# A change to a kernel

A Trainium2 kernel in Tile for eight cores. Each change is traced through the code before it is run; then its result is given, and at the end why.

## The inputs

From the reference program:

~~~python
D_MODEL = 1024
BATCH = 1
SEQ = 256
DEPTH = 2
EPS = 1e-6
HEAD_DIM = 64
ATT_HEADS = 4
ATT_WIDTH = ATT_HEADS * HEAD_DIM
DILATED_PATTERNS = ((128, 1), (512, 4), (2048, 16))
ATT_BLOCK = 128
REL_BUCKETS = 32
REL_MAX_DISTANCE = 2048
GLA_HEADS = 4
GLA_DK = 64
GLA_DV = 128
GLA_RANK = 16
GLA_TAU = 16.0
GLA_CHUNK = 64
CONV_CH = 256
CONV_WIDTH = 3
MIX_WIDTH = ATT_WIDTH + GLA_HEADS * GLA_DV + CONV_CH
SPLIT_SIZES = (ATT_WIDTH, ATT_WIDTH, ATT_WIDTH,
               GLA_HEADS * GLA_DK, GLA_HEADS * GLA_DK,
               GLA_HEADS * GLA_DV, GLA_HEADS * GLA_DV,
               GLA_RANK,
               CONV_CH, CONV_CH, CONV_CH)
IN_COLS = 3 * ATT_WIDTH + 2 * GLA_HEADS * GLA_DK + 2 * GLA_HEADS * GLA_DV + GLA_RANK + 3 * CONV_CH
FFN_DENSE = 2816
N_EXPERTS = 8
TOP_K = 2
FFN_EXPERT = 3584
N_DENSE = (DEPTH + 1) // 2
N_MOE = DEPTH // 2
kernel_name = "hybrid_dilated_gla_shortconv_moe"
_drawn_inputs = setup_float32
def setup_float32(seed: int = 0) -> dict:
    key = jax.random.key(0)
    ks = jax.random.split(key, 20)
    f32 = jnp.float32
    def nrm(k, shape, fan_in):
        return jax.random.normal(k, shape, f32) * fan_in ** -0.5
    def gain(k, shape):
        return 1.0 + 0.02 * jax.random.normal(k, shape, f32)
    return {
        "x": jax.random.normal(ks[0], (BATCH, SEQ, D_MODEL), f32),
        "w_mix_in": nrm(ks[1], (DEPTH, D_MODEL, IN_COLS), D_MODEL),
        "w_mix_out": nrm(ks[2], (DEPTH, MIX_WIDTH, D_MODEL), MIX_WIDTH),
        "g_mix": gain(ks[3], (DEPTH, D_MODEL)),
        "rel_bias": 0.2 * jax.random.normal(ks[4], (REL_BUCKETS, ATT_HEADS), f32),
        "gla_w_gate": nrm(ks[5], (DEPTH, GLA_RANK, GLA_HEADS * GLA_DK), GLA_RANK),
        "gla_b_gate": 0.1 * jax.random.normal(ks[6], (DEPTH, GLA_HEADS * GLA_DK), f32),
        "gla_g_norm": gain(ks[7], (DEPTH, GLA_DV)),
        "conv_w": nrm(ks[8], (DEPTH, CONV_WIDTH, CONV_CH), CONV_WIDTH),
        "g_ffn": gain(ks[9], (DEPTH, D_MODEL)),
        "ffn_w1": nrm(ks[10], (N_DENSE, D_MODEL, FFN_DENSE), D_MODEL),
        "ffn_w3": nrm(ks[11], (N_DENSE, D_MODEL, FFN_DENSE), D_MODEL),
        "ffn_w2": nrm(ks[12], (N_DENSE, FFN_DENSE, D_MODEL), FFN_DENSE),
        "moe_router": nrm(ks[13], (N_MOE, D_MODEL, N_EXPERTS), D_MODEL),
        "moe_w1": nrm(ks[14], (N_MOE, N_EXPERTS, D_MODEL, FFN_EXPERT), D_MODEL),
        "moe_w3": nrm(ks[15], (N_MOE, N_EXPERTS, D_MODEL, FFN_EXPERT), D_MODEL),
        "moe_w2": nrm(ks[16], (N_MOE, N_EXPERTS, FFN_EXPERT, D_MODEL), FFN_EXPERT),
        "g_final": gain(ks[17], (D_MODEL,)),
    }
def setup_float32(seed=0):
    import zlib
    import numpy as np
    out = dict(_drawn_inputs(seed))
    spreads = {}
    factors = {}
    for name, (base, spread) in spreads.items():
        noise = np.random.default_rng([zlib.crc32(name.encode()), seed]).standard_normal(out[name].shape)
        drawn = base * np.exp(spread * noise) if base else spread * noise
        out[name] = __import__('jax').numpy.asarray(drawn.astype(out[name].dtype))
    for name, factor in factors.items():
        out[name] = (out[name] * factor).astype(out[name].dtype)
    return out
def setup_inputs():
    return {k: jnp.asarray(v).astype(jnp.bfloat16) for k, v in setup_float32(0).items()}
~~~

## The kernel

This version passes the check below.

~~~python
import contextlib
import math
import numpy as np
import concourse.bass as bass
from concourse import mybir
F32 = mybir.dt.float32
F16 = mybir.dt.float16
BF = mybir.dt.bfloat16
ACT = mybir.ActivationFunctionType
ALU = mybir.AluOpType
AX = mybir.AxisListType
ENG = mybir.EngineType
GROUP = [list(range(8))]
EPS = 1e-6
CAP = 96
REST = 160
RING = 28
FALLBACK = False
WARM = 6
N_START = 5
N_FFN = 10
N_MIX = 18
MESH = ("core_a", "core_b", "hbm")
PAIR = ("core_a", "core_b")
def input_shard_spec():
    return {
        "w_mix_out": (None, None, MESH),
        "rel_bias": (None, PAIR),
        "gla_w_gate": (None, None, PAIR),
        "gla_b_gate": (None, PAIR),
        "conv_w": (None, None, PAIR),
        "g_ffn": (None, MESH),
        "g_final": (MESH,),
        "ffn_w1": (None, None, MESH),
        "ffn_w3": (None, None, MESH),
        "ffn_w2": (None, MESH, None),
        "moe_router": (None, MESH, None),
        "moe_w1": (None, MESH, None, None),
        "moe_w3": (None, MESH, None, None),
        "moe_w2": (None, MESH, None, None),
    }
def _bucket(d):
    max_exact = 16
    if d < max_exact:
        return d
    r = np.float32(np.log(np.float32(d) / np.float32(max_exact))) / np.float32(math.log(2048 / max_exact))
    return min(max_exact + int(np.float32(r) * np.float32(16)), 31)
def _tables():
    onehot = np.zeros((32, 384), np.float16)
    lnm = np.full((1, 384), -1e30, np.float32)
    for u in range(384):
        d = 255 - u
        if d < 0:
            continue
        m = (1 if d <= 128 else 0) + (1 if d % 4 == 0 else 0) + (1 if d % 16 == 0 else 0)
        if m:
            onehot[_bucket(d), u] = 1
            lnm[0, u] = math.log(m)
    s, t = np.arange(128)[:, None], np.arange(256)[None, :]
    half = np.concatenate([np.eye(128), s < t[:, :128], s <= t % 128], axis=1).astype(np.float16)
    flip = np.eye(128, dtype=np.float32)[::-1].copy()
    return onehot, lnm, half, flip
def kernel(tc, ins, outs):
    nc = tc.nc
    V, A, P, T, S = nc.vector, nc.scalar, nc.gpsimd, nc.tensor, nc.sync
    onehot_np, lnm_np, half_np, flip_np = _tables()
    with contextlib.ExitStack() as st:
        sb = st.enter_context(tc.sbuf_pool(name="sb", bufs=1))
        mw = st.enter_context(tc.sbuf_pool(name="mw", bufs=RING))
        ps = st.enter_context(tc.psum_pool(name="ps", bufs=8))
        st.enter_context(tc.manual_schedule(engines={ENG.PE, ENG.SP, ENG.Activation, ENG.DVE}))
        def tile(name, shape, dt=F32, bufs=1):
            return sb.tile(shape, dt, name=name, tag=name, bufs=bufs)
        def big(dt=F16):
            return sb.tile([128, 2048], dt, name="big", tag="big", bufs=4)
        def big8():
            return big().rearrange("p (r t) -> p r t", r=8)
        def tmp(n=256, p=128):
            return sb.tile([128, 258], F32, name="tmp", tag="tmp", bufs=12)[0:p, 0:n]
        def ring(k):
            return mw.tile([128, 2048], BF, name="w", tag="w").rearrange("p (k f) -> p k f", k=k)
        def bank(dt=F32):
            return ps.tile([128, 512 if dt == F32 else 1024], dt, name="bank", tag="bank", bufs=8)
        def act(out, in_, func, bias=0.0, scale=1.0):
            return A.activation(out=out, in_=in_, func=func, bias=bias, scale=scale)
        def ts(out, in0, s1, op0, s2=None, op1=None, eng=V):
            if op1 is None:
                return eng.tensor_scalar(out=out, in0=in0, scalar1=s1, scalar2=None, op0=op0)
            return eng.tensor_scalar(out=out, in0=in0, scalar1=s1, scalar2=s2, op0=op0, op1=op1)
        def tt(out, in0, in1, op, eng=V):
            return eng.tensor_tensor(out=out, in0=in0, in1=in1, op=op)
        def stt(out, in0, scalar, in1, op0, op1, eng=V):
            return eng.scalar_tensor_tensor(out=out, in0=in0, scalar=scalar, in1=in1, op0=op0, op1=op1)
        def const(name, arr, dt, q=A):
            t = tile(name, list(arr.shape), dt)
            q.dma_start(out=t[:], in_=nc.inline_tensor(arr, name="tab_" + name)[:, :])
            return t
        def xbuf(name, shape, dt=F16):
            t = tile(name, shape, dt)
            shared.append(t[:])
            return t[:]
        shared = []
        mg = hr2 = xbuf("xa", [128, 8, 256])
        hTb = hr = xbuf("xb", [128, 8, 256])
        recv = xbuf("xc", [128, 8, 256])
        yr2 = recv[0:80]
        sall = xbuf("sall", [8, 256], F32)
        la = xbuf("la", [128, 8, 18], F32)
        yr = xbuf("yr", [CAP, 8, 128])
        sa = xbuf("sa", [128, 8, 2], F32)
        cc = st.enter_context(tc.collective(replica_groups=GROUP, shared_outs=shared, sems=12))
        sems = list(cc.sems)
        A.preload_act_table_set("natural_log_exp_and_others")
        x_rows = big(BF).rearrange("p (t d) -> p t d", t=2)
        xin = ins["x"][0].rearrange("(t p) d -> p t d", p=128)
        for t in range(2):
            S.dma_start(out=x_rows[:, t, :], in_=xin[:, t, :])
        gm_b = tile("gm_b", [128, 8], BF)
        rb_b = tile("rb_b", [32, 1], BF)
        vec_b = tile("vec_b", [128, 40], BF)
        vec = tile("vec", [128, 40], F32)
        wg = tile("wg", [128, 2, 64], BF)
        with nc.allow_non_contiguous_dma(reason="small vectors"):
            A.dma_start(out=gm_b[:], in_=ins["g_mix"][0].rearrange("(k p) -> p k", p=128))
            half = const("half", half_np, F16)
            onehot = const("onehot", onehot_np, F16)
            A.dma_start(out=rb_b[:], in_=ins["rel_bias"][:, :])
            lnm = const("lnm", lnm_np, F32)
        vec2_b = tile("vec2_b", [128, 40], BF)
        vec2 = tile("vec2", [128, 40], F32)
        def small(col, n, src, p0=0, p1=128):
            vec_b_ = vec_b if 10 <= col < 20 else vec2_b
            with nc.allow_non_contiguous_dma(reason="small vectors"):
                S.dma_start(out=vec_b_[p0:p1, col : col + n], in_=src)
        ident, strict, causal = half[:, 0:128], half[:, 128:256], half[:, 256:512]
        pid = S.partition_id()
        j = S.snap(pid // 2)
        par = S.snap(pid % 2)
        offs = {}
        vpid = V.partition_id()
        vpar = V.snap(vpid % 2, min_val=0, max_val=1)
        def load_mix_in(l, gate=None, between=()):
            w = tile("wmix", [128, 8, 400], BF)
            wi = ins["w_mix_in"][l].rearrange("(k p) f -> p k f", p=128)
            for dst, even, odd, n in (
                (0, 768 + 64 * j, 64 * j, 64),
                (64, 2304, 2304, 16),
                (80, 1024 + 64 * j, 256 + 64 * j, 64),
                (144, 1792 + 128 * j, 2320 + 64 * j, 64),
                (208, 1856 + 128 * j, 2832 + 64 * j, 64),
                (272, 1280 + 128 * j, 512 + 64 * j, 64),
                (336, 1344 + 128 * j, 2576 + 64 * j, 64),
            ):
                if n == 16:
                    col = even
                else:
                    key = dst
                    if key not in offs:
                        offs[key] = nc.s_assert_within(S.snap(even * (1 - par) + odd * par), 0, 3024, skip_runtime_bounds_check_because="a column offset of w_mix_in for some core")
                    col = offs[key]
                load(w[:, :, dst : dst + n], wi[:, :, bass.ds(col, n)], gate)
                if dst in between:
                    between[dst]()
            return w
        def load_mix_out(l, gate=None):
            w = tile("wout", [128, 8, 128], BF)
            src = ins["w_mix_out"][l]
            load(w[:, 0:8:2], src[256:768, :].rearrange("(r p) d -> p r d", p=128), gate)
            load(w[0:64, 1:8:2], src[0:256, :].rearrange("(r p) d -> p r d", p=64), gate)
            load(w[64:128, 1:8:2], src[768:1024, :].rearrange("(r p) d -> p r d", p=64), gate)
            return w
        def load(dst, src, gate=None):
            d = S.dma_start(out=dst, in_=src)
            if gate is not None:
                tc.add_manual_dep(
                    d.ins, gate.ins.name,
                    mybir.DependencyInfo(mybir.DependencyClass.Sync, mybir.DependencyReason.DATA),
                    reason="paced load",
                )
        def moe_loads():
            while True:
                for g in range(14):
                    f = slice(256 * g, 256 * g + 256)
                    for name in ("moe_w1", "moe_w3"):
                        t = ring(8)
                        yield t, ins[name][0, 0][:, f].rearrange("(k p) f -> p k f", p=128)
                    t = ring(2)
                    yield t, ins["moe_w2"][0, 0][f, :].rearrange("(k p) f -> p k f", p=128)
        moe_iter = moe_loads()
        units = []
        halves = []
        def prefetch(n, gate=None):
            for _ in range(n):
                if not halves:
                    if len(units) == 42:
                        return
                    t, src = next(moe_iter)
                    units.append(t)
                    h = t.shape[1] // 2
                    halves.extend([(t[:, 0:h], src[:, 0:h]), (t[:, h:], src[:, h:])])
                load(*halves.pop(0), gate)
        V.memset(vec_b[:], 0.0)
        V.memset(vec2_b[:], 0.0)
        ones16 = tile("ones16", [128, 512], F16)
        V.memset(ones16[:], 1.0)
        eps = tile("eps", [128, 1])
        V.memset(eps[:], EPS)
        onesb = tile("onesb", [128, 128], BF)
        V.memset(onesb[:], 1.0)
        onesf = tile("onesf", [128, 128], F32)
        V.memset(onesf[:], 1.0)
        def warm(n):
            b = bank()
            for _ in range(n):
                T.matmul(b[:], lhsT=ones16[:, 0:128], rhs=ones16[:], start=True, stop=True)
        warm(8)
        identb = tile("identb", [128, 128], BF)
        V.tensor_copy(identb[:], ident)
        rb16 = tile("rb16", [32, 1], F16)
        V.tensor_copy(rb16[:], rb_b[:])
        brow = bank()
        T.matmul(brow[0:1, 0:384], lhsT=rb16[:], rhs=onehot[:], start=True, stop=True)
        brow_s = tile("brow_s", [1, 384])
        tt(brow_s[:], brow[0:1, 0:384], lnm[:], ALU.add)
        gm = tile("gm", [128, 8])
        V.tensor_copy(gm[:], gm_b[:])
        bscr = nc.dram_tensor("bias_rows", [1, 384], F32)
        bh = tmp()
        def smalls_a():
            small(10, 2, ins["gla_b_gate"].rearrange("l p -> p l"), 0, 64)
            S.dma_start(out=wg[64:80], in_=ins["gla_w_gate"].rearrange("l r c -> r l c"))
        def smalls_b():
            S.dma_start(out=bscr[:, :], in_=brow_s[:])
            small(12, 2, ins["gla_g_norm"].rearrange("l p -> p l"))
            small(14, 6, ins["conv_w"].rearrange("l w p -> p (l w)"), 64, 128)
            S.dma_start(out=flip[:], in_=nc.inline_tensor(flip_np, name="tab_flip")[:, :])
        def bias_rows():
            S.dma_start(out=bh, in_=bass.AP(bscr, 0, [[1, 128], [1, 256]]))
        flip = tile("flip", [128, 128])
        wm = [load_mix_in(0, between={80: smalls_a, 208: smalls_b, 336: bias_rows}), None]
        junk = tile("junk", [128, 1024], BF)
        ssx = tile("ssx", [128, 2])
        for t in range(2):
            A.activation(out=junk[:], in_=x_rows[:, t, :], func=ACT.Square, accum_out=ssx[:, t : t + 1])
        rx = tile("rx", [128, 2])
        act(rx[:], ssx[:], ACT.Ln, bias=eps[:], scale=1.0 / 1024)
        act(rx[:], rx[:], ACT.Exp, scale=-0.5)
        hT0 = big8()
        for k in range(8):
            tp = bank(BF)
            for t in range(2):
                T.transpose(tp[:, 128 * t : 128 * t + 128], x_rows[:, t, 128 * k : 128 * k + 128], identb[:])
            if k % 2 == 0:
                ts(hT0[:, k, :], tp[:, 0:256], gm[:, k : k + 1], ALU.mult)
            else:
                act(hT0[:, k, :], tp[:, 0:256], ACT.Copy, scale=gm[:, k : k + 1])
        xob = tile("xob", [128, 2, 128], BF)
        V.tensor_copy(xob[:], x_rows[:, :, bass.ds(128 * vpid, 128)])
        tpx = bank(BF)
        for t in range(2):
            T.transpose(tpx[:, 128 * t : 128 * t + 128], xob[:, t, :], identb[:])
        xT = tile("xT", [128, 256])
        V.tensor_copy(xT[:], tpx[:, 0:256])
        xTg = tile("xTg", [128, 256])
        dgs = [tmp(128), tmp(128)]
        for t in range(2):
            ts(dgs[t], ident, rx[:, t : t + 1], ALU.mult)
        rbc0 = tmp()
        wdiag = tile("wdiag", [128, 2, 3, 64], F16)
        wg8 = tile("wg8", [128, 2, 64], F16)
        bias = tile("bias", [128, 256])
        def rstd0():
            rb = bank()
            for t in range(2):
                T.matmul(rb[:, 128 * t : 128 * t + 128], lhsT=onesf[:], rhs=dgs[t], start=True, stop=True)
            V.tensor_copy(rbc0, rb[:, 0:256])
            V.tensor_copy(vec[:], vec_b[:])
            ts(wg8[64:80], wg[64:80], 8.0, ALU.mult)
            return rbc0
        def diag0():
            for l in range(2):
                for i in range(3):
                    c = 14 + 3 * l + i
                    ts(wdiag[64:128, l, i, :], half[64:128, 64:128], vec[64:128, c : c + 1], ALU.mult, eng=P)
        def bias0():
            diag0()
            bflip = bank()
            T.matmul(bflip[:, 0:256], lhsT=flip[:], rhs=bh, start=True, stop=True)
            act(bias[:], bflip[:, 0:256], ACT.Copy)
        wo = [load_mix_out(0), None]
        small(8, 2, ins["g_ffn"].rearrange("l p -> p l"))
        small(20, 1, ins["g_mix"][1, bass.ds(128 * pid, 128)].rearrange("(p o) -> p o", o=1))
        small(21, 1, ins["g_final"].rearrange("(p o) -> p o", o=1))
        small(24, 8, ins["moe_router"][0])
        fw = {}
        for name in ("ffn_w1", "ffn_w3"):
            for h in range(2):
                t = mw.tile([128, 2048], BF, name="w", tag="w")[:, 0:1408].rearrange("p (k f) -> p k f", k=4)
                load(t, ins[name][0, 512 * h : 512 * h + 512, :].rearrange("(k p) f -> p k f", p=128))
                fw[name, h] = t
        fw2 = [ring(2), ring(2)]
        load(fw2[0], ins["ffn_w2"][0, 0:256, :].rearrange("(k p) f -> p k f", p=128))
        load(fw2[1][0:96, 0, :], ins["ffn_w2"][0, 256:352, :])
        prefetch(N_START)
        def gather(pairs):
            got = []
            for d, src_, pat in pairs:
                sem = sems.pop(0)
                got.append((sem, cc.remote_dma_broadcast_einops(d, src_, remote_sem=sem, repeat=pat), d))
            for sem, inc, d in got:
                cc.wait_inc(sem, inc, acquire=[d])
        def alltoall(dst, src_):
            sem = sems.pop(0)
            inc = cc.remote_dma_broadcast_einops(dst, src_, remote_sem=sem, rearrange="R p S f -> S p R f")
            cc.wait_inc(sem, inc, acquire=[dst])
        def mix(l, hT, rstd, rcol, extra=None):
            w = wm[l]
            def proj(c0, m, p0=0):
                b = bank()
                for k in range(8):
                    T.matmul(b[p0 : p0 + m, 0:256], lhsT=w[:, k, c0 : c0 + m], rhs=hT[:, k, :], start=(k == 0), stop=(k == 7))
                return b
            def evac(out, src, scale=1.0):
                n = out.shape[0]
                p0 = out.start_partition()
                stt(out, src, scale, rbc[p0 : p0 + n, :], ALU.mult, ALU.mult)
            G = slice(0, 64)
            C = slice(64, 128)
            bg = vec[G, 10 + l : 11 + l]
            up = tile("up", [128, 258], F16)
            P.memset(up[C, 0:2], 0.0)
            if l:
                rbc = rstd()
            pq = proj(0, 80)
            if not l:
                rbc = rstd()
            qa = tile("qa", [80, 256], F16)
            evac(qa[:], pq[0:80, 0:256], scale=0.125)
            pk = proj(80, 64)
            zb = bank()
            T.matmul(zb[G, 0:256], lhsT=wg8[64:80, l, :], rhs=qa[64:80, :], start=True, stop=True)
            az, ez, lz, mz, cum, dd = (tmp() for _ in range(6))
            act(az[G], zb[G, 0:256], ACT.Abs, bias=bg)
            act(ez[G], az[G], ACT.Exp, scale=-1.0)
            act(lz[G], ez[G], ACT.Ln, bias=1.0)
            ka = tile("ka", [64, 256], F16)
            evac(ka[:], pk[G, 0:256])
            ts(mz[G], zb[G, 0:256], bg, ALU.add, 0.0, ALU.min)
            pc = proj(144, 128)
            sb_ = bank()
            T.matmul(sb_[:, 0:256], lhsT=qa[G, 128:256], rhs=ka[:, 0:256], start=True, stop=True)
            T.matmul(sb_[:, 256:384], lhsT=qa[G, 0:128], rhs=ka[:, 0:128], start=True, stop=True)
            c_sb = tile("c_sb", [128, 256], F32)
            evac(c_sb[:], pc[:, 0:256])
            vb = []
            for t in range(2):
                b = bank()
                for k in range(8):
                    T.matmul(
                        b[:, 0:128], lhsT=hT[:, k, 128 * t : 128 * t + 128], rhs=w[:, k, 272:400], start=(k == 0), stop=(k == 7)
                    )
                vb.append(b)
            if extra is not None:
                extra()
            pv = proj(336, 64, 64)
            warm(4)
            V.tensor_tensor_scan(out=cum[G], data0=mz[G], data1=lz[G], initial=0.0, op0=ALU.add, op1=ALU.subtract)
            e2 = tmp()
            act(e2, c_sb[:], ACT.Exp, scale=-1.0)
            act(e2, e2, ACT.Ln, bias=1.0)
            act(e2, e2, ACT.Exp, scale=-1.0)
            mid = cum[G, 63:256:128]
            tt(
                dd[G].rearrange("p (b t) -> p b t", b=2),
                cum[G].rearrange("p (b t) -> p b t", b=2),
                mid.unsqueeze(2).to_broadcast([64, 2, 128]),
                ALU.subtract,
            )
            rd = tile("rd", [128, 1])
            ts(dd[G], dd[G], -576.0, ALU.max, 576.0, ALU.min)
            tt(rd[G], cum[G, 191:192], cum[G, 63:64], ALU.subtract)
            eq, ek, kt, qt = (tmp() for _ in range(4))
            act(ek[G], dd[G], ACT.Exp, scale=-1.0 / 16)
            act(eq[G], dd[G], ACT.Exp, scale=1.0 / 16)
            act(rd[G], rd[G], ACT.Exp, scale=1.0 / 16)
            lg = tile("lg", [128, 384])
            mx = tile("mx", [128, 2])
            sm = tile("sm", [128, 2])
            pr = tile("pr", [128, 384], F16)
            parts = ((0, 0, 256), (1, 256, 128))
            for t, c, n in parts:
                V.tensor_tensor_reduce(
                    out=lg[:, c : c + n], in0=sb_[:, c : c + n], in1=bias[:, 256 - n : 256], scale=1.0, scalar=-3e38,
                    op0=ALU.add, op1=ALU.max, accum_out=mx[:, t : t + 1],
                )
            ts(mx[:], mx[:], -1.0, ALU.mult)
            cv = tmp()
            evac(cv[C], pv[C, 0:256])
            tt(up[C, 2:258], c_sb[0:64, :], c_sb[64:128, :], ALU.mult)
            tt(kt[G], ka[:], ek[G], ALU.mult)
            tt(qt[G], qa[G], eq[G], ALU.mult)
            kl = tile("kl", [128, 128])
            ts(kl[G], kt[G, 0:128], rd[G, 0:1], ALU.mult)
            for t, c, n in parts:
                A.activation(
                    out=pr[:, c : c + n], in_=lg[:, c : c + n], func=ACT.Exp, bias=mx[:, t : t + 1], accum_out=sm[:, t : t + 1]
                )
            v_sb = tile("v_sb", [128, 2, 128], F16)
            for t in range(2):
                act(v_sb[:, t, :], vb[t][:, 0:128], ACT.Copy, scale=rcol()[:, t : t + 1])
            yb = bank()
            for i in range(3):
                T.matmul(yb[C, 0:256], lhsT=wdiag[C, l, i, :], rhs=up[C, i : i + 256], start=(i == 0), stop=(i == 2))
            ab = bank()
            for o, lh, q in ((0, kt[G, 0:128], 0), (128, kt[G, 128:256], 128), (256, kl[G], 128)):
                T.matmul(ab[:, o : o + 128], lhsT=lh, rhs=qt[G, q : q + 128], start=True, stop=True)
            V.reciprocal(out=sm[:], in_=sm[:])
            for t, c, n in parts:
                ts(pr[:, c : c + n], pr[:, c : c + n], sm[:, t : t + 1], ALU.mult)
            at = tile("at", [128, 384], F16)
            tt(at[:, 0:256], ab[:, 0:256], causal, ALU.mult)
            act(at[:, 256:384], ab[:, 256:384], ACT.Copy)
            ptb = bank(F16)
            for i in range(3):
                T.transpose(ptb[:, 128 * i : 128 * i + 128], pr[:, 128 * i : 128 * i + 128], ident)
            ob = bank()
            T.matmul(ob[:, 0:128], lhsT=v_sb[:, 0, 0:128], rhs=at[:, 0:128], start=True, stop=True)
            T.matmul(ob[:, 128:256], lhsT=v_sb[:, 1, 0:128], rhs=at[:, 128:256], start=True, stop=False)
            T.matmul(ob[:, 128:256], lhsT=v_sb[:, 0, 0:128], rhs=at[:, 256:384], start=False, stop=True)
            pt = tile("pt", [128, 384], F16)
            V.tensor_copy(pt[:], ptb[:, 0:384])
            osq = tile("osq", [128, 256], BF)
            act(osq[:], ob[:, 0:256], ACT.Square)
            oa = bank()
            T.matmul(oa[G, 0:128], lhsT=v_sb[:, 0, 0:64], rhs=pt[:, 256:384], start=True, stop=True)
            T.matmul(oa[G, 128:256], lhsT=v_sb[:, 0, 0:64], rhs=pt[:, 0:128], start=True, stop=False)
            T.matmul(oa[G, 128:256], lhsT=v_sb[:, 1, 0:64], rhs=pt[:, 128:256], start=False, stop=True)
            sqb = bank()
            T.matmul(sqb[:, 0:256], lhsT=onesb[:], rhs=osq[:], start=True, stop=True)
            both = tile("both", [128, 2, 256], F16)
            tt(both[C, 1], yb[C, 0:256], cv[C, :], ALU.mult)
            if l == 0:
                V.tensor_copy(vec2[:], vec2_b[:])
                pre_g(8)
            sg, og, rg = tmp(), tmp(), tmp()
            stt(sg, c_sb[:], vec[:, 12 + l : 13 + l], e2, ALU.mult, ALU.mult)
            act(both[G, 1], oa[G, 0:256], ACT.Copy)
            tt(og, ob[:, 0:256], sg, ALU.mult)
            act(rg, sqb[:, 0:256], ACT.Ln, bias=eps[:], scale=1.0 / 128)
            act(rg, rg, ACT.Exp, scale=-0.5)
            tt(both[:, 0], og, rg, ALU.mult)
            mixed = tile("mixed", [128, 256], F16)
            ready = V.tensor_copy(mixed[:], both[:, bass.ds(vpar, 1), :].rearrange("p a t -> p (a t)"))
            warm(9)
            return mixed, ready
        def outproj(l, mixed, ready, n):
            gather([(mg, mixed[:], "R p f -> S p R f")])
            prefetch(n, ready)
            b = bank()
            for k in range(8):
                T.matmul(b[:, 0:256], lhsT=wo[l][:, k, :], rhs=mg[:, k, :], start=(k == 0), stop=(k == 7))
            return b
        def share_h(b, after):
            xg = tile("xg", [128, 256], F16)
            gcol = share_h.g
            warm(3)
            stt(xg[:], b[:, 0:256], vec2[:, gcol : gcol + 1], xTg[:], ALU.mult, ALU.add)
            tt(xT[:], xT[:], b[:, 0:256], ALU.add)
            sq = tile("sq", [128, 256], BF)
            act(sq[:], xT[:], ACT.Square)
            sb1 = bank()
            T.matmul(sb1[0:1, 0:256], lhsT=onesb[:, 0:1], rhs=sq[:], start=True, stop=True)
            srow = tile("srow", [1, 256])
            ready = V.tensor_copy(srow[:], sb1[0:1, 0:256])
            warm(5)
            hT = hTb
            gather([(hT, xg[:], "R p f -> S p R f"), (sall, srow[:], "R p f -> S (R p) f")])
            after(ready)
            rr = tile("rr", [128, 258])
            def rstd(cols=True):
                rb = bank()
                T.matmul(rb[:, 0:256], lhsT=onesf[0:8, :], rhs=sall, start=True, stop=True)
                for t in range(2 if cols else 0):
                    T.matmul(
                        rb[:, 256 + t : 257 + t], lhsT=sall[:, 128 * t : 128 * t + 128], rhs=onesf[0:8, 0:1], start=True, stop=True
                    )
                n = 258 if cols else 256
                act(rr[:, 0:n], rb[:, 0:n], ACT.Ln, bias=eps[:], scale=1.0 / 1024)
                act(rr[:, 0:n], rr[:, 0:n], ACT.Exp, scale=-0.5)
                return rr[:, 0:256]
            return hT, rstd, (lambda: rr[:, 256:258])
        def pre_g(gcol):
            ts(xTg[:], xT[:], vec2[:, gcol : gcol + 1], ALU.mult)
            share_h.g = gcol
        def combine(part, n, ready):
            warm(10)
            alltoall(recv, part)
            prefetch(n, ready)
            b = bank()
            for k in range(8):
                T.matmul(b[:, 0:256], lhsT=ident, rhs=recv[:, k, :], start=(k == 0), stop=(k == 7))
            return b
        def after_mix0(ready):
            wm[1] = load_mix_in(1, ready)
            wo[1] = load_mix_out(1, ready)
            prefetch(N_FFN, ready)
        mixed, ready = mix(0, hT0, rstd0, lambda: rx, extra=bias0)
        hT, rstd, rcol = share_h(outproj(0, mixed, ready, 3), after_mix0)
        pre_g(20)
        gT = tile("gT", [128, 3, 256], F16)
        rbc = rstd(False)
        fts = ((0, 128), (128, 128), (256, 96))
        pend = None
        for f, (f0, m) in enumerate(fts):
            b1, b3 = bank(), bank()
            for b, w in ((b1, "ffn_w1"), (b3, "ffn_w3")):
                for k in range(8):
                    T.matmul(
                        b[0:m, 0:256], lhsT=fw[w, k // 4][:, k % 4, f0 : f0 + m], rhs=hT[:, k, :], start=(k == 0), stop=(k == 7)
                    )
            a1, a3, s1 = tmp(), tmp(), tmp()
            tt(a1[0:m], b1[0:m, 0:256], rbc[0:m], ALU.mult)
            act(s1[0:m], a1[0:m], ACT.Exp, scale=-1.0)
            act(s1[0:m], s1[0:m], ACT.Ln, bias=1.0)
            act(s1[0:m], s1[0:m], ACT.Exp, scale=-1.0)
            if pend is not None:
                pend()
            tt(a3[0:m], b3[0:m, 0:256], rbc[0:m], ALU.mult)
            tt(a3[0:m], a3[0:m], a1[0:m], ALU.mult)
            def pend(m=m, f=f, s1=s1, a3=a3):
                tt(gT[0:m, f, :], s1[0:m], a3[0:m], ALU.mult)
        pend()
        part = big8()
        pbs = [bank() for _ in range(4)]
        for f0, f1 in ((0, 1), (1, 2), (2, 3)):
            for r in range(8):
                for f in range(f0, f1):
                    m = fts[f][1]
                    T.matmul(
                        pbs[r // 2][:, 256 * (r % 2) : 256 * (r % 2) + 256],
                        lhsT=fw2[f // 2][0:m, f % 2, 128 * r : 128 * r + 128],
                        rhs=gT[0:m, f, :],
                        start=(f == 0 and r % 2 == 0),
                        stop=(f == 2 and r % 2 == 1),
                    )
        for r in range(0, 8, 2):
            dst = part[:, r : r + 2, :].rearrange("p a b -> p (a b)")
            if r % 4 == 0:
                ready = V.tensor_copy(dst, pbs[r // 2][:])
            else:
                act(dst, pbs[r // 2][:], ACT.Copy)
        hT, rstd, rcol = share_h(combine(part, 3, ready), lambda ready: prefetch(N_MIX, ready))
        mixed, ready = mix(1, hT, rstd, rcol)
        pre_g(9)
        wrg = tile("wrg", [128, 8])
        ts(wrg[:], vec2[:, 24:32], vec2[:, 9:10], ALU.mult)
        iota = tile("iota", [128, 256])
        P.iota(iota[:], pattern=[[1, 256]], base=1, channel_multiplier=0, allow_small_or_imprecise_dtypes=True)
        b = outproj(1, mixed, ready, 3)
        tt(xT[:], xT[:], b[:, 0:256], ALU.add)
        xg = tile("xg", [128, 256], F16)
        stt(xg[:], b[:, 0:256], vec2[:, 9:10], xTg[:], ALU.mult, ALU.add)
        sq = tile("sq", [128, 256], BF)
        act(sq[:], xT[:], ACT.Square)
        lb = bank()
        for t in range(2):
            T.matmul(lb[:, 9 * t : 9 * t + 8], lhsT=xT[:, 128 * t : 128 * t + 128], rhs=wrg[:], start=True, stop=True)
        for t in range(2):
            T.matmul(lb[:, 9 * t + 8 : 9 * t + 9], lhsT=sq[:, 128 * t : 128 * t + 128], rhs=onesb[:, 0:1], start=True, stop=True)
        tp = bank(F16)
        for t in range(2):
            T.transpose(tp[:, 128 * t : 128 * t + 128], xg[:, 128 * t : 128 * t + 128], ident)
        lp = tile("lp", [128, 18])
        V.tensor_copy(lp[:], lb[:, 0:18])
        xr = tile("xr", [128, 256], F16)
        hr_ready = act(xr[:], tp[:, 0:256], ACT.Copy)
        warm(WARM)
        gather([(la, lp[:], "R p f -> S p R f"), (hr, xr[:], "R p f -> S p R f")])
        ls = tile("ls", [128, 2, 9])
        V.tensor_reduce(
            out=ls[:].rearrange("p a b -> p (a b)"), in_=la.rearrange("p r c -> p c r"), axis=AX.X, op=ALU.add
        )
        r0 = tile("r0", [128, 2])
        act(r0[:], ls[:, :, 8], ACT.Ln, bias=eps[:], scale=1.0 / 1024)
        act(r0[:], r0[:], ACT.Exp, scale=-0.5)
        top = tile("top", [128, 2, 8])
        for t in range(2):
            V.max(out=top[:, t, :], in_=ls[:, t, 0:8])
        logit = ls[:, :, 0:8]
        bc8 = lambda ap: ap.to_broadcast([128, 2, 8])
        sel = tile("sel", [128, 2, 8])
        tt(sel[:], logit, bc8(top[:, :, 1:2]), ALU.is_ge)
        sel16 = tile("sel16", [128, 2, 8], F16)
        V.tensor_copy(sel16[:], sel[:])
        pb = bank()
        T.matmul(pb[:, 0:16], lhsT=strict, rhs=sel16[:].rearrange("p a b -> p (a b)"), start=True, stop=False)
        T.matmul(pb[:, 8:16], lhsT=ones16[:, 0:128], rhs=sel16[:, 0, :], start=False, stop=True)
        T.matmul(pb[0:1, 16:24], lhsT=ones16[:, 0:1], rhs=sel16[:, 0, :], start=True, stop=False)
        T.matmul(pb[0:1, 16:24], lhsT=ones16[:, 0:1], rhs=sel16[:, 1, :], start=False, stop=True)
        pos = tile("pos", [128, 2, 8])
        stt(pos[:], pb[:, 0:16].rearrange("p (a b) -> p a b", a=2), 1.0, sel[:], ALU.add, ALU.mult)
        own = tile("own", [128, 2])
        V.tensor_copy(own[:], pos[:, :, bass.ds(vpid, 1)].rearrange("p a b -> p (a b)"))
        def weights_of_experts():
            cmax = tile("cmax", [1, 1])
            V.tensor_reduce(out=cmax[:], in_=pb[0:1, 16:24], axis=AX.X, op=ALU.max)
            V.tensor_copy(cnt[:], cmax[:])
            dif = tile("dif", [128, 2, 9])
            tt(dif[:, :, 0:8], logit, bc8(top[:, :, 0:1]), ALU.subtract)
            tt(dif[:, :, 8:9], top[:, :, 1:2], top[:, :, 0:1], ALU.subtract)
            tt(dif[:], dif[:], r0[:].unsqueeze(2).to_broadcast([128, 2, 9]), ALU.mult)
            act(dif[:], dif[:], ACT.Exp)
            den = tile("den", [128, 2, 1])
            ts(den[:], dif[:, :, 8:9], 1.0, ALU.add)
            V.reciprocal(out=den[:], in_=den[:])
            tt(wt[:], dif[:, :, 0:8], bc8(den[:]), ALU.mult)
        cnt = tile("cnt", [1, 1], mybir.dt.int32)
        wt = tile("wt", [128, 2, 8])
        def slot_weights(base, c, t):
            sw = tile("sw", [128, 8, CAP], F16, bufs=2)[:, :, 0:c]
            for e in range(8):
                ts(sw[:, e, :], iota[:, base : base + c], pos[:, t, e : e + 1], ALU.is_equal, wt[:, t, e : e + 1], ALU.mult, eng=P)
            return sw
        def flip_weights(sw, c, t, swT):
            b = bank(F16)
            for e in range(8):
                T.transpose(b[0:c, 128 * e : 128 * e + 128], sw[:, e, :], ident)
            dst = swT[0:c, t].rearrange("p e k -> p (e k)")
            if t:
                act(dst, b[0:c, :], ACT.Copy)
            else:
                V.tensor_copy(dst, b[0:c, :])
        def scatter_rows(base, c):
            swT = big().rearrange("p (t e k) -> p t e k", t=2, e=8)
            for t in range(2):
                flip_weights(slot_weights(base, c, t), c, t, swT)
            return swT
        def moe_pass(base, cap, weights, aside=()):
            sx = tile("sx", [128, 2, REST], F16)[:, :, 0:cap]
            for t in range(2):
                ts(sx[:, t, :], iota[:, base : base + cap], own[:, t : t + 1], ALU.is_equal, r0[:, t : t + 1], ALU.mult)
            hs = big()[:, 0 : 8 * cap].rearrange("p (a b) -> p a b", a=8)
            per = 512 // cap // 2 * 2
            for r in range(0, 8, per):
                n = min(per, 8 - r)
                b = bank()
                for i in range(n):
                    for t in range(2):
                        T.matmul(
                            b[:, cap * i : cap * i + cap],
                            lhsT=hr[:, r + i, 128 * t : 128 * t + 128],
                            rhs=sx[:, t, :],
                            start=(t == 0),
                            stop=(t == 1),
                        )
                src = b[:, 0 : n * cap].rearrange("p (a b) -> p a b", a=n)
                if r % 4 == 0:
                    V.tensor_copy(hs[:, r : r + n, :], src)
                else:
                    act(hs[:, r : r + n, :], src, ACT.Copy)
            yb = [bank() for _ in range(8 // per)]
            gets = []
            def second(g):
                w2 = weights[3 * g + 2]
                for i in range(2):
                    for r in range(8):
                        T.matmul(
                            yb[r // per][:, cap * (r % per) : cap * (r % per) + cap],
                            lhsT=w2[:, i, 128 * r : 128 * r + 128],
                            rhs=gets[g][:, i, :],
                            start=(g == 0 and i == 0 and r % per == 0),
                            stop=(g == 13 and i == 1 and r % per == per - 1),
                        )
            for g in range(14):
                bb = [bank(), bank()]
                o3 = 0
                n = 2 * cap
                def first(b, o, w):
                    for i in range(2):
                        for k in range(8):
                            T.matmul(
                                b[:, o + cap * i : o + cap * i + cap],
                                lhsT=w[:, k, 128 * i : 128 * i + 128],
                                rhs=hs[:, k, :],
                                start=(k == 0),
                                stop=(k == 7),
                            )
                first(bb[0], 0, weights[3 * g])
                se = tile("se", [128, 2 * REST], F32, bufs=2)[:, 0:n]
                z1, z3 = bb[0][:, 0:n], bb[1][:, o3 : o3 + n]
                act(se, z1, ACT.Exp, scale=-1.0)
                act(se, se, ACT.Ln, bias=1.0)
                act(se, se, ACT.Exp, scale=-1.0)
                tt(se, se, z1, ALU.mult)
                if g in aside:
                    aside[g]()
                if g:
                    second(g - 1)
                first(bb[1], o3, weights[3 * g + 1])
                ge = tile("ge", [128, 2 * REST], F16, bufs=3)[:, 0:n]
                tt(ge, se, z3, ALU.mult)
                gets.append(ge.rearrange("p (a b) -> p a b", a=2))
            second(13)
            yT = big()[:, 0 : 8 * cap].rearrange("p (a b) -> p a b", a=8)
            for i, b in enumerate(yb):
                src = b[:, 0 : per * cap].rearrange("p (a b) -> p a b", a=per)
                if i % 2 == 0:
                    V.tensor_copy(yT[:, per * i : per * i + per, :], src)
                else:
                    act(yT[:, per * i : per * i + per, :], src, ACT.Copy)
            return yT
        def rows_of(yT, c0, c, y):
            for h in range(2):
                b = bank(F16)
                for r in range(4):
                    T.transpose(b[0:c, 128 * r : 128 * r + 128], yT[:, 4 * h + r, c0 : c0 + c], ident)
                src = b[0:c, 0:512].rearrange("p (r d) -> p r d", r=4)
                if h:
                    act(y[:, 4:8], src, ACT.Copy)
                else:
                    V.tensor_copy(y[:, 0:4], src)
        def residual(b):
            for t in range(2):
                T.matmul(
                    b[:, 128 * t : 128 * t + 128], lhsT=xT[:, 128 * t : 128 * t + 128], rhs=identf[:], start=(t == 0), stop=False
                )
        def add_up(b, terms, last):
            for t in range(2):
                for n, (swT, y, c) in enumerate(terms):
                    for e in range(8):
                        T.matmul(
                            b[:, 128 * t : 128 * t + 128],
                            lhsT=swT[0:c, t, e, :],
                            rhs=y[:, e, :],
                            start=False,
                            stop=(last and t == 1 and n == len(terms) - 1 and e == 7),
                        )
        identf = tile("identf", [128, 128])
        gbc = tile("gbc", [128, 128])
        def final_gain():
            V.tensor_copy(identf[:], ident)
            b = bank()
            dg = tmp(128)
            ts(dg, ident, vec2[:, 21:22], ALU.mult)
            T.matmul(b[:, 0:128], lhsT=onesf[:], rhs=dg, start=True, stop=True)
            act(gbc[:], b[:, 0:128], ACT.Copy)
        sws = []
        swT = big().rearrange("p (t e k) -> p t e k", t=2, e=8)
        prefetch(84, hr_ready)
        yT = moe_pass(
            0, CAP, units, {
                0: weights_of_experts,
                1: lambda: sws.extend(slot_weights(0, CAP, t) for t in range(2)),
                6: lambda: flip_weights(sws[0], CAP, 0, swT),
                8: final_gain,
                10: lambda: flip_weights(sws[1], CAP, 1, swT),
            }
        )
        ys = tile("ys", [CAP, 8, 128], F16)
        rows_of(yT, 0, CAP, ys[:])
        xb = bank()
        residual(xb)
        warm(5)
        alltoall(yr, ys[:])
        if FALLBACK:
            n_tok = nc.values_load(cnt[0:1, 0:1], min_val=0, max_val=256)
            with tc.If(n_tok > CAP):
                again = []
                for _ in range(42):
                    t, src = next(moe_iter)
                    load(t, src)
                    again.append(t)
                yT = moe_pass(CAP, REST, again)
                ys2 = big()[0:80].rearrange("p (s f) -> p s f", s=8)
                for n in range(2):
                    rows_of(yT, 80 * n, 80, ys2[:, :, 128 * n : 128 * n + 128])
                alltoall(yr2, ys2)
                add_up(
                    xb,
                    [(scatter_rows(CAP + 80 * n, 80), yr2[:, :, 128 * n : 128 * n + 128], 80) for n in range(2)],
                    False,
                )
        add_up(xb, [(swT, yr, CAP)], True)
        x2 = xb[:, 0:256].rearrange("p (a b) -> p a b", a=2)
        sp = tile("sp", [128, 2])
        xg2 = tile("xg2", [128, 2, 128], F16)
        for t in range(2):
            A.activation(out=junk[:, 0:128], in_=x2[:, t, :], func=ACT.Square, accum_out=sp[:, t : t + 1])
        tt(xg2[:], x2, gbc[:].unsqueeze(1).to_broadcast([128, 2, 128]), ALU.mult)
        gather([(sa, sp[:], "R p f -> S p R f"), (hr2, xg2[:].rearrange("p a b -> p (a b)"), "R p f -> S p R f")])
        s2 = tile("s2", [128, 2])
        V.tensor_reduce(out=s2[:], in_=sa.rearrange("p r c -> p c r"), axis=AX.X, op=ALU.add)
        act(s2[:], s2[:], ACT.Ln, bias=eps[:], scale=1.0 / 1024)
        act(s2[:], s2[:], ACT.Exp, scale=-0.5)
        of = big(BF).rearrange("p (t d) -> p t d", t=2)
        for t in range(2):
            for h in range(2):
                ts(
                    of[:, t, 512 * h : 512 * h + 512].rearrange("p (r d) -> p r d", r=4),
                    hr2[:, 4 * h : 4 * h + 4, 128 * t : 128 * t + 128],
                    s2[:, t : t + 1],
                    ALU.mult,
                )
                q = A if h else S
                q.dma_start(
                    out=outs[0][0, 128 * t : 128 * t + 128, 512 * h : 512 * h + 512], in_=of[:, t, 512 * h : 512 * h + 512]
                )
~~~

## The check

Each version is built for the chip and then run in the instruction-level simulator with its race detector on. The run must end, and the outputs must be finite and agree with the reference within bounds. A version can fail by a data race, a semaphore race, a deadlock, NaN or inf, wrong values, a read of memory that it has not written, or a refusal by the build. The simulator fills memory that was never written with NaN and refuses most reads of bytes that still belong to an earlier tile. Tile gives a tile its slot at its first write; tiles of one tag take their slots in the order in which the code first writes them, while other ready work may be reordered; a deadlock over slots is found when the kernel is built.

## Change 1, to the kernel above

~~~diff
--- before.py
+++ after.py
@@ -15,7 +15,7 @@
 CAP = 96
 REST = 160
 RING = 28
-FALLBACK = False
+FALLBACK = True
 WARM = 6
 N_START = 5
 N_FFN = 10
@@ -108,7 +108,7 @@
         la = xbuf("la", [128, 8, 18], F32)
         yr = xbuf("yr", [CAP, 8, 128])
         sa = xbuf("sa", [128, 8, 2], F32)
-        cc = st.enter_context(tc.collective(replica_groups=GROUP, shared_outs=shared, sems=12))
+        cc = st.enter_context(tc.collective(replica_groups=GROUP, shared_outs=shared, sems=13))
         sems = list(cc.sems)
         A.preload_act_table_set("natural_log_exp_and_others")
         x_rows = big(BF).rearrange("p (t d) -> p t d", t=2)
@@ -617,7 +617,7 @@
         cnt = tile("cnt", [1, 1], mybir.dt.int32)
         wt = tile("wt", [128, 2, 8])
         def slot_weights(base, c, t):
-            sw = tile("sw", [128, 8, CAP], F16, bufs=2)[:, :, 0:c]
+            sw = tile("sw", [128, 8, max(CAP, 80)], F16, bufs=2)[:, :, 0:c]
             for e in range(8):
                 ts(sw[:, e, :], iota[:, base : base + c], pos[:, t, e : e + 1], ALU.is_equal, wt[:, t, e : e + 1], ALU.mult, eng=P)
             return sw
~~~

### Trace

1. Hunk 1 sets `FALLBACK = True`, so the `if FALLBACK:` block is built: `nc.values_load` of `cnt`, `tc.If(n_tok > CAP)`, 42 more ring tiles, `moe_pass(CAP, REST, again)`, `ys2`, one more `alltoall`, `add_up` into `xb`. Tags touched: `w`, `big`, `bank`, `sx`, `se`, `ge`, `sw`. Hunk 2 raises `sems` from 12 to 13. Hunk 3 widens `sw` to `max(96, 80)` = 96, no change in size.

2. Semaphores popped. Mix 0 `outproj` 1, `share_h` 2 (3), `combine` 1 (4), second `share_h` 2 (6), `outproj(1)` 1 (7), `la`/`hr` 2 (9), `alltoall(yr)` 1 (10), final `sa`/`hr2` 2 (12). The block's `alltoall(yr2, ys2)` adds one: 13. The pool has 13, so `sems.pop(0)` never meets an empty list.

3. Does the branch agree across cores? `cnt` is the maximum of the eight counts in `pb[0:1, 16:24]`, computed from gathered `la`, which is the same on every core. All cores therefore branch alike, and the exchange inside has all its partners. 256 tokens with top 2 over 8 experts average 64 each; `CAP` 96 passes without the block, so the maximum is probably at most 96 and the branch is skipped at run time.

4. Is `pb[0:1,16:24]` right? Its `start=True` clears bits for the bank's first quadrant after columns 0:16 are finished; data stay. Then two matmuls sum both tiles. `cnt` is int32 written by `tensor_copy` from fp32: fine. It is written inside `weights_of_experts`, run at g = 0 of the first pass, before `values_load`.

5. Ring in the block. `moe_iter` is a `while True` generator, so 42 tiles follow the first 42. `prefetch(84, hr_ready)` exhausts the 42 units, 28 slots. The block writes 42 new tiles by `load(t, src)` on SP before `moe_pass` is traced. SP, PE, Activation and DVE follow manual order. Tile 29 of the block waits for the release of the block's tile 1, whose readers are PE instructions later in program text. Is that a cycle? SP waits on PE; PE's pass does not wait on later SP work except the loads it needs in order. The first pass has the same shape: `prefetch(84, ...)` issues the rest of the 42 before `moe_pass` is traced, with slots recycled. The loads do not depend on anything after `moe_pass` on SP, so no cycle.

6. `big` slots, four. Main order: `x_rows`, `hT0`, `part`, `swT`, `hs`, `yT`, then block `hs`, `yT`, `ys2`, `scatter_rows` ×2, then `of`. First-write order: `hs` of the first pass precedes `swT`, since `flip_weights` runs at g = 6. Live entering the block: `swT` only, as `add_up(xb, [(swT, yr, CAP)], True)` reads it afterwards. `hs`(2) dies after g = 13, `yT`(2) after `rows_of`; `ys2` dies after the exchange. The two `scatter_rows` tiles are both live at `add_up`: with `swT`, three live. `ys2` is a fourth, released when the exchange has read it. At most four are needed.

7. Sizes. `8 * cap` = 1280 ≤ 2048; `per` = 512 // 160 // 2 * 2 = 2. `yb` takes 4 banks, 320 columns each. `bb` adds 2 per g, and `xb` holds one from `residual(xb)`: 4 + 1 + 2 = 7, with the eighth allowing overlap at g+1. In `hs`, r = 0,2,4,6 use `r % 4`; fine. `bb` 2·160 = 320 ≤ 512.

8. `yb` flags: `r % 2 == 0` starts each bank, once at g = 0, i = 0; the second column group finds its bits clear and overwrites. Stop marks at r odd. Sound.

9. `xb` across the branch: `residual` starts, with `start=(t == 0)`; add-ups use `start=False`. `add_up(..., False)` leaves the group open, and the last closes it. Taken or not, sums hold.

10. `yr2 = recv[0:80]` is [80, 8, 256]; `ys2` is `big()[0:80]` as [80, 8, 256], and `rows_of` with c = 80 writes `y[:, 4:8]` of [80, 8, 128]. Shapes agree. `recv` was last read by the `combine` matmuls, and later gathers by all cores follow those reads. `slot_weights` with c = 80 fits 96; `iota` reaches 96+160 = 256.

11. Does a collective inside `tc.If` build, with GpSimd work and manual order? `slot_weights` runs on P, `values_load` reaches engines. The Trainium skill does not say. The printed block is complete and its constants (`REST`, `yr2`) fit exactly.

12. No fault found. Riskiest is the exchange and ring reuse inside `tc.If`; the identical `cnt` on every core and the thirteenth semaphore close it. The forecast is a pass.

Verdict before the run: it passes the check (chance of passing: 70 in 100).

### Result

The version deadlocked.

~~~text
concourse.bass_interp.DeadlockException: Deadlock detected!
Tile big_2048 (needed by I-1960, BassTileConditionalBlock from kernel.py::767) is waiting for a slot of tag 'big' (without tag= or offset=, a tile's tag is its name) of pool 'sb' (bufs=4); only 1 of that tag's slots is held (by big_975), but this control-flow block can't start until as many are free as its body uses.
If the tiles on a line above must be live at the same time, raise bufs= for their tag or give some of them another tag.
Core 0, ins I-3017, InstMatmult from kernel.py::731 deadlocked waiting for instruction I-1960, BassTileConditionalBlock from kernel.py::767 to start in instruction I-3017
Core 0, ins I-3017, InstMatmult from kernel.py::731 deadlocked waiting for instruction I-3016, InstMatmult from kernel.py::731 to start in instruction I-3017
Core 0, ins I-3017, InstMatmult from kernel.py::731 deadlocked waiting for instruction I-3000, InstMatmult from kernel.py::731 to start in instruction I-3017
Core 0, ins I-3021, InstMatmult from kernel.py::731 deadlocked waiting for instruction I-3020, InstMatmult from /op
~~~

## Trying a fix

The message says the conditional block at 767 needs tag `big` (bufs=4), that `big_975` holds one slot, and that the block starts only when as many are free as its body uses. The holder is likely `swT`: it is written in the first pass and read by the last `add_up`. The body writes five: `hs`, `yT`, `ys2` and two from `scatter_rows`. Step 6 counts at most three live there, and three are free, so the demand is likely four, lives ignored. `FALLBACK = True` sets it off. The matmul at 731 only waits for the block; the list is cut. A repair must leave every slot free; `swT` can take `wmix`, dead after mix 1. `xb` holds one of eight `bank` slots across the block; the patch gives it its own bank too.

~~~diff
--- before.py
+++ after.py
@@ -81,5 +81,5 @@
             return mw.tile([128, 2048], BF, name="w", tag="w").rearrange("p (k f) -> p k f", k=k)
         def bank(dt=F32):
-            return ps.tile([128, 512 if dt == F32 else 1024], dt, name="bank", tag="bank", bufs=8)
+            return ps.tile([128, 512 if dt == F32 else 1024], dt, name="bank", tag="bank", bufs=7)
         def act(out, in_, func, bias=0.0, scale=1.0):
             return A.activation(out=out, in_=in_, func=func, bias=bias, scale=scale)
@@ -746,5 +746,5 @@
             act(gbc[:], b[:, 0:128], ACT.Copy)
         sws = []
-        swT = big().rearrange("p (t e k) -> p t e k", t=2, e=8)
+        swT = sb.tile([128, 2048], F16, name="swT", tag="wmix", bufs=1).rearrange("p (t e k) -> p t e k", t=2, e=8)
         prefetch(84, hr_ready)
         yT = moe_pass(
@@ -759,5 +759,5 @@
         ys = tile("ys", [CAP, 8, 128], F16)
         rows_of(yT, 0, CAP, ys[:])
-        xb = bank()
+        xb = ps.tile([128, 512], F32, name="xb", tag="xb", bufs=1)
         residual(xb)
         warm(5)
~~~

No tile live across the block then shares a tag with its body. `swT` needs 4096 of the 6400 bytes of `wmix`, so SBUF does not grow, and PSUM stays at 7 + 1 = 8 banks. The pass with `REST` keeps four `yb` banks and two `bb` banks, six of seven; `mix` stays below seven too. The remaining risk is a second fault behind this one, in the 42 loads over 28 slots or the exchange inside `tc.If`. Chance of passing: 66 in 100.

The patched version passed the check.

The run confirms that the version builds and passes the check; it was not run on a chip. The patch cures the fault: `swT` leaves `big`. It gives up one `bank` slot of rotation. "A repair must leave every slot free" is too wide: what the rule asks here is enough free slots of `big` for the body, and the message also offers a larger `bufs`. "lives ignored" guesses past the message, which names `big` alone, and so does giving `xb` its own bank. The matmul I-3017 also waits for I-3016 and I-3000, two matmuls of the same line.

## Why change 1 failed

The deciding rule comes from the message: for a tag whose held slots belong to tiles that the body does not use, the block starts only when as many slots are free as its body uses. With three free, the body's unprinted figure must exceed three; the patched version builds with four free, so it is four. The slot of `swT` is released only by matmuls after the block, which wait for the block: a cycle. Before the change `FALLBACK = False` kept the block unbuilt.

The build stops while the instructions are being ordered, so no program exists and nothing reaches a chip.

The trace in hindsight. Step 6 went wrong: "At most four are needed." It visited the right tag and saw that `swT` stays live, but counted tiles as if the body could take slots one by one while earlier ones drained. Nothing tested what the `tc.If` needs before it starts. A conditional is scheduled as one discrete unit, so for `big`, whose one held slot belongs to a tile that the body does not use, the slots free at entry are what counts for its start.

Step 11 raised the conditional, then closed it because the "constants (`REST`, `yr2`) fit exactly", which says nothing about slots. Step 5 closed the ring partly with "The first pass has the same shape", although the second set of loads sits inside the conditional; the patched version, which builds with those loads unchanged, bears out its result. Whether its run took the branch is not shown. Step 12 named the exchange and ring reuse as riskiest and left out `big`. The counts in steps 2 and 7 hold.

To carry over. When a change builds a conditional block, count for each pool tag the slots held across it by tiles that the body does not use and whose reads after the join wait for the block, and compare the slots left at entry with what the block needs to start; slots that such outer tiles hold cannot come free while the block waits to start.
